# A change to a kernel

A Trainium2 kernel in raw Bass. Each change is traced through the code before it is run; then its result is given, and at the end why.

## The inputs

From the reference program:

~~~python
D_MODEL = 1024
BATCH = 1
SEQ = 256
DEPTH = 4
N_MIXERS = 3
HEAD_DIM = 64
N_HEADS = 12
MIX_WIDTH = N_HEADS * HEAD_DIM
N_MEM = 256
N_MEM_HEADS = 4
MEM_WIDTH = N_MEM_HEADS * HEAD_DIM
ROPE_DIM = HEAD_DIM // 4
ROPE_THETA = 500000.0
POS_OFFSET_RANGE = 8192
IDX_HEADS = 8
IDX_DIM = 64
TOPK_MAX = 256
QBLOCK_A = 64
DIL_PAIRS = ((128, 1), (512, 4), (2048, 16))
B_GROUP_HEADS = 4
B_V_DIM = MIX_WIDTH // B_GROUP_HEADS
MOBA_BLOCK = 256
MOBA_TOPK = 3
QBLOCK_C = 16
D_FF = -(-8 * D_MODEL // (3 * 256)) * 256
ALPHA = (2 * DEPTH) ** 0.25
BETA = (8 * DEPTH) ** -0.25
LN_EPS = 1e-5
WIDTH_A = 3 * MIX_WIDTH + IDX_HEADS * IDX_DIM + IDX_HEADS + IDX_DIM + MEM_WIDTH
WIDTH_BC = 3 * MIX_WIDTH + MEM_WIDTH
DEPTH_2 = 2
RW_HEADS = 8
RW_HEAD = 64
RW_DIM = RW_HEADS * RW_HEAD
RW_LORA_W = 64
RW_LORA_A = 64
RW_LORA_G = 128
RW_SPLITS = [RW_DIM, 2 * RW_DIM, 3 * RW_DIM, 3 * RW_DIM + RW_LORA_W,
             3 * RW_DIM + RW_LORA_W + RW_LORA_A]
SG_GROUPS = 4
SG_CHUNK = 128
def setup_inputs(seed=0):
    out = dict(first_inputs(seed))
    for name, value in second_inputs(seed + 1).items():
        if name != "x":
            out[name + "_2"] = value
    return out
def setup_inputs(seed=0):
    import zlib
    import numpy as np
    out = dict(_drawn_inputs(seed))
    spreads = {}
    factors = {'mem_ln_g': 8.0,
     'mem_ln_b': 5.239,
     'idx_kn_g': 6.04,
     'idx_kn_b': 8.0,
     'rw_w2_2': 8.0,
     'rw_a0_2': 2.786,
     'rw_k_k_2': 6.945,
     'rw_k_a_2': 4.851,
     'rw_gn_g_2': 8.0,
     'rw_gn_b_2': 8.0,
     'sg_ln_g_2': 8.0,
     'sg_ln_b_2': 8.0,
     'mla_q_norm_2': 8.0,
     'mla_kv_norm_2': 8.0,
     'moe_b_group_2': 8.0,
     'moe_b_expert_2': 8.0}
    for name, (base, spread) in spreads.items():
        noise = np.random.default_rng([zlib.crc32(name.encode()), seed]).standard_normal(out[name].shape)
        drawn = base * np.exp(spread * noise) if base else spread * noise
        out[name] = jnp.asarray(drawn.astype(out[name].dtype))
    for name, factor in factors.items():
        out[name] = (out[name] * factor).astype(out[name].dtype)
    return out
~~~

## The kernel

This version passes the check below. Parts that the changes do not touch are left out, as marked.

~~~python
import math
from contextlib import ExitStack, contextmanager
import numpy as np
import concourse.bass as bass
from concourse import mybir
ALU = mybir.AluOpType
ACT = mybir.ActivationFunctionType
AX = mybir.AxisListType
F32 = mybir.dt.float32
I32 = mybir.dt.int32
U32 = mybir.dt.uint32
P = 128
D = 1024
SEQ = 256
NT = SEQ // P
# ... lines 16 to 45 left out
GROUPS, PER_GROUP = 4, 8
EXPERTS = GROUPS * PER_GROUP
MOE_FF = 512
TOGETHER = 4
ROUNDS = EXPERTS // TOGETHER
PIECES = 6 * TOGETHER
PLACES = P // TOGETHER
COLUMNS = EXPERTS
# ... lines 54 to 58 left out
def expert_slots(first, layer):
# ... lines 60 to 72 left out
    last = ring_first + [s for s in cycle[:rest - whole] if s not in ring_first]
    places = once + cycle * (whole // len(cycle)) + last
    taken, earlier = {}, []
# ... lines 76 to 97 left out
CONST_PARTS = [("ident", P), ("causal", NT * SEQ), ("dilated", 3 * NT * SEQ), ("inv_freq", ROPE_HALF),
               ("rw_masks", 2 * P), ("rw_compact", 4 * RW_CHUNK), ("rw_levels", 6 * RW_CHUNK), ("rw_turned", RW_CHUNK), ("rw_eye", RW_CHUNK),
               ("rw_chunk", 2), ("sg_mask", P),
               ("rope2_cos", NT * 16), ("rope2_sin", NT * 16), ("numbers", EXPERTS), ("places", PLACES), ("one", P),
               ("earlier", P), ("all", P)]
# ... lines 103 to 106 left out
ROUTER_PARTS = ("numbers", "places", "one", "earlier", "all")
ROUTER_CONST = 640
def router_const(name):
    lo = ROUTER_CONST + CONST_AT[name][0] - CONST_AT["numbers"][0]
    return slice(lo, lo + CONST_AT[name][1])
def mixer_const(name):
    lo = CONST_AT[name][0] - CONST_AT["rw_masks"][0]
    return slice(lo, lo + CONST_AT[name][1])
def shape_constants():
    c = np.zeros((P, CONST_WIDTH), np.float32)
    def put(name, a):
        at, n = CONST_AT[name]
# ... lines 119 to 143 left out
    put("numbers", np.tile(np.arange(EXPERTS), (P, 1)))
    put("places", np.tile(np.arange(PLACES), (P, 1)))
    put("one", np.broadcast_to(row == 0, (P, P)))
    put("earlier", row < col)
    put("all", np.ones((P, P)))
    return c
class Tally:
    def __init__(self, sem, ahead=0):
        self.sem = sem
        self.n = -ahead
        self.turn = None
    def skip(self, k=1):
        self.n += k
    def next(self, k=1):
        self.n += k
        return self.value()
    def due(self):
        self.n += 1
        return self.turn is not None or self.n > 0
    def value(self):
        if self.turn is None:
            return self.n
        i, per = self.turn
        assert self.n > 0
        return i * per + self.n
@contextmanager
def rounds(eng, count, per):
    first = {t: t.n for t in per}
# ... lines 172 to 181 left out
def build(nc, A, out):
    ctx = ExitStack()
    with ctx:
        def sem(name):
            return ctx.enter_context(nc.semaphore(name))
        def psum(name, banks):
            return ctx.enter_context(nc.psum_tensor(name, [P, banks, 512], F32))
        ring = ctx.enter_context(nc.sbuf_tensor("ring", [P, RING, SLOT], F32))
# ... lines 190 to 199 left out
        def at(offset, *dims):
            n = math.prod(dims)
            assert offset + n <= ARENA, (offset, dims)
            v = arena[:, offset:offset + n]
            if len(dims) == 1:
                return v
            names = "abcde"[:len(dims)]
            return v.rearrange(f"p ({' '.join(names)}) -> p {' '.join(names)}",
                               **dict(zip(names, dims)))
# ... lines 209 to 211 left out
        PROJ = 6144
# ... lines 213 to 254 left out
        def row_sums(kind):
            if kind == LATENT:
                more = late_row_sums.rearrange("p a b n -> p (a b) n")
                places = [mla_row_sums[:, n, :] for n in range(8)] + [more[:, n, :] for n in range(4)]
                return [places[3 * u:3 * u + 3] for u in range(4)]
# ... lines 260 to 271 left out
        GATE = PROJ
        gates = at(GATE, NT, COLUMNS)
        logits36 = at(GATE + 80, NT, GROUPS + EXPERTS)
        picked = at(GATE + 160, NT, GROUPS, PER_GROUP)
        group_hot = at(GATE + 224, NT, GROUPS)
        group8 = at(GATE + 240, NT, 8)
        top8 = at(GATE + 256, NT, 8)
        router = at(GATE + 272, NT, 16)
        hot = at(GATE + 304, NT, EXPERTS)
        numbers = at(GATE + 368, EXPERTS)
        chosen = at(GATE + 400, NT, COLUMNS)
# ... lines 283 to 289 stand in the diff
        pair_h = at(PAIR + 1536, MOE_FF)
        pair_hT = at(PAIR + 2048, 4, P)
        spreadT = at(PAIR + 2560, NT, P)
        pair_y = at(PAIR + 2816, D)
        gathering = at(PAIR + 3840, NT, P)
        gated = at(PAIR + 4096, NT, P)
        moe_sum = at(2048, NT, D)
        moe_x = at(PAIR + 4352, NT, 2, 4, P)
# ... lines 298 to 357 left out
        lin = psum("lin", 4)
        trp = psum("trp", 2)
        sco = psum("sco", 2)
        slot_full = [sem(f"slot_full{s}") for s in range(X_PLACE + 1)]
        slots_used = sem("slots_used")
        x_loaded, second_tile_loaded, input_loaded = sem("x_loaded"), sem("second_tile_loaded"), sem("input_loaded")
        proj_done = sem("proj_done")
        tr_full, tr_done = sem("tr_full"), sem("tr_done")
# ... lines 366 to 385 left out
        selected, selection_used = sem("selected"), sem("selection_used")
        x_ordered = sem("x_ordered")
        first_half_loaded = sem("first_half_loaded")
        pair_out, combined, y_added = sem("pair_out"), sem("combined"), sem("y_added")
# ... lines 390 to 398 left out
        vec_for_pe, vec_for_act = sem("vec_for_pe"), sem("vec_for_act")
# ... lines 400 to 413 left out
        dve_step = sem("dve_step")
# ... lines 415 to 431 left out
        def logit_columns(t, causal_pair):
            lo = t * (P if causal_pair else SEQ)
            return slice(lo, lo + (P * (t + 1) if causal_pair else SEQ))
        def turned_columns(k, causal_pair):
            return slice(k * SEQ, 384 if causal_pair and k else k * SEQ + SEQ)
# ... lines 437 to 440 left out
        def unit_columns(t, g=None):
            n = P * (t + 1)
            lo = 3 * P * t
            return slice(lo, lo + 3 * n) if g is None else slice(lo + n * g, lo + n * g + n)
        def product_banks(u):
            if u % 2 == 0:
                a, b, c, d = sco[:, 0, :], trp[:, 0, :], trp[:, 1, :], sco[:, 1, :]
# ... lines 448 to 451 left out
        out_banks = {1: trp[:, 0, :], 6: trp[:, 1, :], 5: sco[:, 0, :], 2: lin[:, 0, :], 3: lin[:, 1, :], 7: lin[:, 2, :], 4: lin[:, 3, :]}
# ... lines 453 to 461 left out
        def _(sp):
# ... lines 463 to 521 left out
            def load_moe(layer):
# ... lines 523 to 538 left out
                slots, earlier = expert_slots(place[0], layer)
# ... lines 540 to 548 left out
                for m, src in enumerate(sources()):
                    s = slots[m]
                    if earlier[m] is not None:
                        sp.wait_ge(slots_used, before + earlier[m] + 1)
# ... lines 553 to 684 left out
        def _(pe):
# ... lines 686 to 701 left out
            t_selected, t_out = Tally(selected), Tally(pair_out)
            t_gm = Tally(gm_done, ahead=2)
            t_vec, t_act = Tally(vec_for_pe), Tally(act_for_pe)
# ... lines 705 to 715 left out
            def mm(o, lhsT, rhs, start=True, stop=True, one_group=True):
                return nc.tensor.matmul(o, lhsT, rhs, start=start, stop=stop, skip_group_check=not one_group)
# ... lines 718 to 859 left out
            def transposes(pieces, free_slots=0):
# ... lines 861 to 864 left out
                for j, src in enumerate(pieces):
                    ins = nc.tensor.transpose(trp[0:src.free_size(), b, j * P:(j + 1) * P], src, ident[:, :])
                    if j == len(pieces) - 1:
                        ins.then_inc(tr_full, 1)
# ... lines 869 to 977 left out
            def first_block_pairs(kind, proj):
                def qk(qb, kb):
                    return [[(qkT[64 * e:64 * e + 64, qb, :], qkT[64 * e:64 * e + 64, kb, :])] for e in range(2)]
                def columns_of(source, lo):
                    return [[source[:, k, lo + 64 * e:lo + 64 * e + 64] for k in range(NT)] for e in range(2)]
# ... lines 983 to 1136 left out
            def mixer_ab():
# ... lines 1138 to 1150 left out
                pe.wait_ge(vec_for_pe, t_vec.next())
# ... lines 1152 to 1163 left out
                pe.wait_ge(vec_for_pe, t_vec.next())
# ... lines 1165 to 1169 left out
                for t, banks in ((0, lin[:, 2:4, :]), (1, trp[:, :, :])):
                    mm(banks[:, 0, :], loraT[0:64, t, 0, :], ring[0:64, lora, 0:512])
                    mm(banks[:, 1, :], loraT[64:128, t, 0, :], ring[64:128, lora, 0:512]).then_inc(pe_for_vec, 1)
# ... lines 1173 to 1192 left out
                pe.wait_ge(vec_for_pe, t_vec.next())
# ... lines 1194 to 1197 left out
                pe.wait_ge(vec_for_pe, t_vec.next())
# ... lines 1199 to 1204 left out
                def columns(t, pair):
# ... lines 1206 to 1270 left out
                for t in range(NT):
                    pe.wait_ge(z_done, t + 1)
                    for pair in range(PAIRS):
                        for o in range(2):
                            for e in range(2):
                                h = 2 * pair + o
                                last = mm(lin[parts[e], o, columns(t, pair)], rw_XT[parts[e], t, h, :], rw_Z[parts[e], t, head(h)],
                                          start=t + pair == 0, stop=t == NT - 1 and pair == PAIRS - 1)
                last.then_inc(sa_full, 1)
                def own_values(t, e):
                    for pair in range(PAIRS):
                        for o in range(2):
                            h = 2 * pair + o
                            mm(lin[parts[o], 2 + e, columns(t, pair)], p_ab[parts[e], t, 512 + 64 * h:576 + 64 * h],
# ... lines 1285 to 1287 left out
                for t in range(NT):
                    for pair in range(PAIRS):
                        for o in range(2):
                            for e in range(2):
                                h = 2 * pair + o
                                last = mm(sco[parts[o], e, columns(t, pair)], rw_kk[parts[e], t, head(h)], rw_XT[parts[e], t, h, :])
                last.then_inc(wt_full, 1)
                own_values(0, 1)
                for t in range(NT):
                    for e in range(2):
                        n = 2 * t + e
                        if n:
                            pe.wait_ge(state_done, n)
                            pe.wait_ge(wt_done, t + 1)
                            for pair in range(PAIRS):
                                for o in range(2):
                                    last = mm(lin[parts[e], o, columns(t, pair)], rw_WT[parts[o], t, P * pair + 64 * e:P * pair + 64 * e + 64],
                                              rw_state[parts[o], pair, :], start=False, stop=pair == PAIRS - 1, one_group=False)
# ... lines 1306 to 1308 left out
                            for pair in range(PAIRS):
                                for o in range(2):
                                    last = mm(sco[parts[e], o, columns(t, pair)], rwT[t][parts[o], pair, 1, parts[e]], rw_state[parts[o], pair, :])
                            last.then_inc(rs_full, 1)
                        pe.wait_ge(sa_done, n + 1)
                        if n < 3:
                            for pair in range(PAIRS):
                                for o in range(2):
                                    h = 2 * pair + o
                                    last = mm(lin[parts[o], 2 + e, columns(t, pair)], rw_b[parts[e], t, head(h)], rw_SA[parts[e], o, head(pair)],
                                              start=False, stop=pair == PAIRS - 1, one_group=False)
                            last.then_inc(state_full, 1)
                        for pair in range(PAIRS):
                            for o in range(2):
                                h = 2 * pair + o
                                last = mm(trp[parts[e], t, head(h)], rw_G[parts[e], t, h, 1, :], rw_SA[parts[e], o, head(pair)],
# ... lines 1325 to 1355 left out
            def mla():
# ... lines 1357 to 1379 left out
                pe.wait_ge(vec_for_pe, t_vec.next())
# ... lines 1381 to 1401 left out
                pe.wait_ge(vec_for_pe, t_vec.next())
# ... lines 1403 to 1408 left out
                for b in range(MLA_HEADS // 2):
                    both = [slice(64 * e, 64 * e + 64) for e in range(2)]
# ... lines 1411 to 1462 left out
            def next_values():
                even_lin()
                o, w = half_bank()
                for ins in memory_values(o, w):
                    yield
# ... lines 1468 to 1474 stand in the diff
                await_transposes()
                s = slot(5)
# ... lines 1477 to 1481 left out
                for t in range(NT):
# ... lines 1483 to 1487 left out
                    for k in range(KD):
                        if t == 1 and k == 4:
# ... lines 1490 to 1503 stand in the diff
                t_columns.skip(tr_items[0])
                expert_rows = [slice(n * PLACES, (n + 1) * PLACES) for n in range(TOGETHER)]
# ... lines 1506 to 1521 left out
                def expert_parts(k):
                    parts = []
                    for _ in range(TOGETHER):
                        s = next(next_slot)
# ... lines 1526 to 1539 stand in the diff
                        if n == 0:
                            pe.wait_ge(first_half_loaded, 16 * TOGETHER * (layer + 1))
                        else:
# ... lines 1543 to 1560 left out
                def combine_half(n):
                    if n == 0:
                        pe.wait_ge(y_added, t_y.n)
                    for t in (1, 0):
                        mm(lin[:, 2 * (1 - t) + n, :], spreadT[:, t, :], pair_y[:, n * 512:(n + 1) * 512]).then_inc(combined, 1)
                def combine(t):
                    for n in range(2):
# ... lines 1568 to 1580 stand in the diff
                            for k in range(4):
                                for r, wk in zip(expert_rows, parts):
                                    last = mm(sco[r, gate_or_up, :], rowsT[:, 4 * half + k, r], wk[:, k, :],
                                              start=half + k == 0, stop=half == 1 and k == 3)
# ... lines 1585 to 1590 left out
                    for half in range(2):
                        every_second = pair_h[:, half * 256:(half + 1) * 256].rearrange("p (f k) -> p k f", k=2)
                        for f in range(2):
                            b = 2 * half + f
                            last = nc.tensor.transpose(trp[:, banks[0], b * P:(b + 1) * P], every_second[:, f, :], ident[:, :])
                    last.then_inc(tr_full, 1)
# ... lines 1597 to 1600 left out
                    pe.wait_ge(selected, t_selected.next())
                    for t in range(NT):
                        last = nc.tensor.transpose(trp[:, banks[1], t * P:(t + 1) * P], gated[:, t, :], ident[:, :])
                    last.then_inc(tr_full, 1)
# ... lines 1605 to 1610 left out
                    for half in range(2):
                        if i == ROUNDS - 1 and half == 1:
# ... lines 1613 to 1615 left out
                        for f in range(2):
                            for n in range(2):
                                for r, wd in zip(expert_rows, parts):
                                    last = mm(lin[r, n, :], pair_hT[:, 2 * half + f, r], wd[:, f, n * 512:(n + 1) * 512],
                                              start=half + f == 0, stop=half + f == 2)
                                    if f + n == 2:
                                        last.then_inc(slots_used, 1)
                                    elif half + f + n == 0 and r == expert_rows[0]:
                                        last.then_inc(selection_used, 1)
# ... lines 1625 to 1631 stand in the diff
                tr_items[0] += 4 * ROUNDS
                t_tr.skip(4 * ROUNDS)
                pe.wait_ge(pair_out, t_out.next())
                t_loaded, t_hidden, t_added = Tally(rest_loaded[layer]), Tally(rest_hidden[layer]), Tally(rest_added[layer])
                with pe.If(overflow):
                    pe.wait_ge(y_added, t_y.n + 2)
                    with rounds(pe, EXPERTS, {t_loaded: 96, t_hidden: 4, t_added: 1}):
# ... lines 1639 to 1664 left out
            for layer in range(FIRST_LAYERS):
# ... lines 1666 to 1719 left out
                def index_scores():
# ... lines 1721 to 1723 left out
                    for t in range(NT):
                        for h in range(0, IDX_HEADS, 4):
                            for step in range(2):
                                for o in range(2):
# ... lines 1728 to 1730 left out
                                    r = slice(64 * o, 64 * o + 64)
# ... lines 1732 to 1821 left out
        def _(act):
            used = Tally(slots_used)
            t_tr, t_smax, t_pt, t_pv = Tally(tr_full), Tally(smax_done), Tally(pt_full), Tally(pv_full)
            t_dots, t_added = Tally(dots_full), Tally(score_added, ahead=2)
            t_first, t_complete = Tally(first_products), Tally(unit_complete)
            t_vec, t_pe = Tally(vec_for_act), Tally(pe_for_act)
# ... lines 1828 to 1844 left out
            def evacuate_transposes(dst, rows=P, scale=1.0):
                b = tr_items[0] % 2
                tr_items[0] += 1
                act.wait_ge(tr_full, t_tr.next())
# ... lines 1849 to 1855 left out
            def columns(dstT):
                for t in range(NT):
                    tile_columns(dstT, t)
            def attend_pairs(kinds, between=None):
# ... lines 1860 to 1872 left out
                def turned(i, e):
# ... lines 1874 to 1878 left out
                    nc.scalar.activation(pair_PT[j % 2][:, e, 0:n], trp[:, e, 0:n], ACT.Copy).then_inc(pair_PT_done, 1)
# ... lines 1880 to 1895 left out
            def unit_turns(u):
                if u:
                    act.wait_ge(unit_summed, u)
                for e in range(2):
                    act.wait_ge(unit_turned, 2 * u + e + 1)
                    nc.scalar.activation(unit_PT[:, e, 0:384], trp[:, e, 0:384], ACT.Copy).then_inc(unit_PT_done, 1)
# ... lines 1902 to 1936 left out
            def mixer_ab():
# ... lines 1938 to 1961 left out
                act.wait_ge(vec_for_act, t_vec.next())
# ... lines 1963 to 1968 left out
                def sigmoids(t):
                    act.wait_ge(vec_for_act, t_vec.next())
# ... lines 1971 to 2089 left out
            def moe(layer):
# ... lines 2091 to 2095 left out
                for t in range(NT):
                    act.wait_ge(vec_for_act, t_vec.next())
# ... lines 2098 to 2101 left out
                banks = [tr_items[0] % 2, 1 - tr_items[0] % 2]
                def gathered():
                    for half in range(2):
                        act.wait_ge(tr_full, t_tr.next())
# ... lines 2106 to 2113 left out
                for i in range(ROUNDS):
# ... lines 2115 to 2118 left out
                    act.wait_ge(slots_used, used.next(2 * TOGETHER))
# ... lines 2120 to 2123 left out
                    act.wait_ge(tr_full, t_tr.next())
                    nc.scalar.activation(pair_hT.rearrange("p a b -> p (a b)"), trp[:, banks[0], :], ACT.Copy).then_inc(tr_done, 1)
                    act.wait_ge(tr_full, t_tr.next())
                    nc.scalar.activation(spreadT.rearrange("p a b -> p (a b)"), trp[:, banks[1], 0:NT * P], ACT.Copy).then_inc(tr_done, 1)
                    if i + 1 < ROUNDS:
                        gathered()
                    if i == ROUNDS - 1:
                        act.wait_ge(lin_full, t_lin.next())
                        nc.scalar.activation(pair_y[:, 0:512], lin[:, 0, :], ACT.Copy).then_inc(pair_out, 1)
                        act.wait_ge(slots_used, used.next(2 * TOGETHER))
                        nc.scalar.activation(pair_y[:, 512:D], lin[:, 1, :], ACT.Copy).then_inc(pair_out, 1)
                        break
                    act.wait_ge(slots_used, used.next(2 * TOGETHER))
# ... lines 2137 to 2142 left out
                with act.If(overflow):
                    with rounds(act, EXPERTS, {t_gate_up: 4}):
# ... lines 2145 to 2147 left out
            columns(xT)
            for layer in range(FIRST_LAYERS):
# ... lines 2150 to 2154 left out
                if layer == 0:
# ... lines 2156 to 2159 left out
                    act.wait_ge(vec_for_act, t_vec.next())
# ... lines 2161 to 2221 left out
                columns(xT)
            for layer in range(SECOND_LAYERS):
# ... lines 2224 to 2229 left out
                if layer == 0:
                    used.skip(1)
                    columns(second_memT)
# ... lines 2233 to 2236 left out
                if layer + 1 < SECOND_LAYERS:
# ... lines 2238 to 2240 left out
                    columns(xT)
# ... lines 2242 to 2244 left out
        def _(pool):
# ... lines 2246 to 2256 left out
            def settle(ins):
                ins.then_inc(pool_step, 1)
                pool.wait_ge(pool_step, t_step.next())
# ... lines 2260 to 2266 left out
            def add_bonus(t):
                v = p_ab[:, t, 1024:1536].rearrange("p (h d) -> p h d", h=RW_HEADS)
                bonus = rw_bonus[:, t, :].unsqueeze(2).to_broadcast([P, RW_HEADS, 64])
# ... lines 2270 to 2314 left out
        def _(dve):
# ... lines 2316 to 2323 left out
            t_first, t_middle, t_unit_silu = Tally(first_copied), Tally(middle_products), Tally(unit_silu_done)
            t_complete, t_tokens, t_used_sums = Tally(unit_complete), Tally(tokens_summed), Tally(rows_sums_used)
            t_root = Tally(root_done)
# ... lines 2327 to 2333 stand in the diff
            ring_fill = [0] * RING
            place = [0]
            def passed(n, loads=1):
# ... lines 2337 to 2374 left out
            def add_and_normalise(alpha):
# ... lines 2376 to 2382 left out
                for h in range(2):
                    half = x[:, 1, 512 * h:512 * h + 512]
                    dve.wait_ge(slots_used, complete - 2 + 2 * h)
                    ins = V.scalar_tensor_tensor(half, half, alpha, lin[:, 2 + h, :], ALU.mult, ALU.add)
# ... lines 2387 to 2392 left out
                    last = V.bn_stats(bn[:, 1, h * 6:h * 6 + 6], half)
# ... lines 2394 to 2396 left out
            def rotate(heads, cos, sin, half, scratch=rope_tmp, dst=None):
                dst = heads if dst is None else dst
                n = heads.shape[1]
                a, b = heads[:, :, 0:half], heads[:, :, half:2 * half]
                c = cos.unsqueeze(1).to_broadcast([P, n, half])
                s = sin.unsqueeze(1).to_broadcast([P, n, half])
                tmp = [scratch[:, j, 0:n * half].rearrange("p (n f) -> p n f", n=n) for j in range(4)]
# ... lines 2404 to 2408 left out
                V.tensor_tensor(dst[:, :, 0:half], tmp[0], tmp[1], ALU.subtract)
                return V.tensor_tensor(dst[:, :, half:2 * half], tmp[2], tmp[3], ALU.add)
            def mask_units(masks):
                n = 0
                for u in range(2):
# ... lines 2414 to 2424 left out
                    V.tensor_reduce(unit_max[:, u, :, :].rearrange("p e t -> p (e t)"), unit_maxes.rearrange("p g x -> p x g"), AX.X, ALU.min).then_inc(unit_maxima, 1)
# ... lines 2426 to 2437 left out
            def store_unit(u, banks):
                flat = banks.rearrange("p a b -> p (a b)")
# ... lines 2440 to 2442 left out
                V.tensor_tensor(mixT[:, 3 * u:3 * u + 3, :], flat[:, 0:3 * SEQ].rearrange("p (j q) -> p j q", j=3),
                                unit_rinv.unsqueeze(1).to_broadcast([P, 3, SEQ]), ALU.mult).then_inc(unit_stored, 1)
                dve.wait_ge(unit_stored, u + 1)
            def attend_pairs(masks, blocks, between=None):
                base, count = pairs_done[0], len(masks)
                pairs_done[0] += count
                def maxima(i):
# ... lines 2450 to 2453 left out
                    for e in range(2):
                        if mask is None:
                            ins = V.tensor_reduce(pair_max[:, j % 3, e, :], logit_bank(j, e).rearrange("p (t k) -> p t k", t=NT), AX.X, ALU.max,
# ... lines 2457 to 2481 left out
            def cross_attention():
                def maxima(h):
                    dve.wait_ge(logit_full, t_logit.next())
                    V.tensor_reduce(negmax[:, h % 2, :], sco[:, h % 2, :].rearrange("p (t k) -> p t k", t=NT), AX.X, ALU.max, negate=True).then_inc(smax_done, 1)
# ... lines 2486 to 2515 left out
            def select_keys():
                for t in range(NT):
# ... lines 2518 to 2522 left out
                    V.tensor_scalar(dsa_mask[:, t, :], idx_score[:, t, :], TAKEN, 1.0, ALU.is_equal, ALU.subtract).then_inc(dve_step, 1)
# ... lines 2524 to 2549 left out
            def sum_rows(base, u):
# ... lines 2551 to 2553 left out
                sum_weights([matrix], *[[late_sums[:, u % 3, i, :].unsqueeze(1)] for i in range(2)],
                            [kept_sums[:, u % FFN_HELD, :].unsqueeze(1)]).then_inc(rows_summed, 1)
# ... lines 2556 to 2575 left out
            def ffn():
                base = place[0]
                sum_tokens()
                for u in range(FFN_UNITS):
# ... lines 2580 to 2589 left out
                    V.tensor_tensor(unit_parts[:, 0:2, :, :], unit_common.unsqueeze(1).to_broadcast([P, 2, 2, P]), c, ALU.add).then_inc(dve_step, 1)
# ... lines 2591 to 2608 left out
            def add_products_and_normalise(alpha, out_first=out_first, out_third=out_third):
# ... lines 2610 to 2614 left out
                def half(t, h):
# ... lines 2616 to 2650 left out
            def centre_and_scale(v, sq, n, eps):
                m = v.shape[1]
                s = stat8[:, 0, 0:m]
                V.tensor_reduce(s, v, AX.X, ALU.add).then_inc(dve_step, 1)
# ... lines 2655 to 2661 left out
                V.tensor_reduce(s, sq, AX.X, ALU.add).then_inc(dve_step, 1)
# ... lines 2663 to 2667 left out
            def mixer_ab():
                def settle(ins):
                    ins.then_inc(dve_step, 1)
                    dve.wait_ge(dve_step, t_step.next())
# ... lines 2672 to 2694 left out
                V.tensor_tensor(ws, ws, ring[:, sg, 1540:1540 + P].unsqueeze(1).to_broadcast([P, SG_GROUPS, P]), ALU.mult).then_inc(vec_for_pe, 1)
# ... lines 2696 to 2703 left out
                ins.then_inc(vec_for_pe, 1)
# ... lines 2705 to 2716 left out
                for t in range(NT):
                    for g in range(SG_GROUPS):
                        c = slice(P * g, P * g + P)
# ... lines 2720 to 2724 left out
                for t, banks in ((0, lin[:, 2:4, :]), (1, trp[:, :, :])):
                    dve.wait_ge(pe_for_vec, t_pe.next())
                    V.tensor_tensor(rw_rate[t], banks[:, 0, :], w0, ALU.add)
                    V.tensor_tensor(rw_gain[t], banks[:, 1, :], a0, ALU.add).then_inc(vec_for_act, 1)
                dve.wait_ge(pe_for_vec, t_pe.next())
                V.tensor_copy(rw_g, sco[:, :, :])
                for t in range(NT):
                    dve.wait_ge(act_for_vec, t_act.next())
                    V.tensor_scalar(rw_rate[t], rw_rate[t], -math.exp(-0.5), None, ALU.mult).then_inc(vec_for_pe, 1)
# ... lines 2734 to 2738 left out
                settle(V.tensor_reduce(stat8.rearrange("p t h -> p (t h)"), rw_square.rearrange("p t (h d) -> p (t h) d", h=RW_HEADS), AX.X, ALU.add))
# ... lines 2740 to 2750 left out
                def bonuses(t):
# ... lines 2752 to 2754 left out
                    settle(V.tensor_reduce(rw_bonus[:, t, :], heads(rw_tmp), AX.X, ALU.add))
# ... lines 2756 to 2775 left out
                def mask(name, level=0):
                    lo = mixer_const(name).start + RW_CHUNK * level
                    return ring[:, const, lo:lo + RW_CHUNK].unsqueeze(1).to_broadcast([P, RW_HEADS, RW_CHUNK])
                def mask_products(t, u):
                    dve.wait_ge(gm_full, 2 * t + u + 1)
                    compact = ring[:, const, mixer_const("rw_compact")].unsqueeze(1).to_broadcast([P, 2, 4 * RW_CHUNK])
# ... lines 2782 to 2821 left out
                def update_state(t, e):
# ... lines 2823 to 2828 left out
                    V.tensor_tensor(rw_state, own, rw_decay[:, t, :, e].unsqueeze(2).to_broadcast([P, 4, 64]), ALU.mult).then_inc(state_done, 1)
                    dve.wait_ge(state_done, n + 1)
                def read_output(t):
                    dve.wait_ge(y_full, t + 1)
                    dve.wait_ge(rs_done, 2 * t + 1)
                    V.tensor_tensor(rw_y[t], trp[:, t, :], rw_rS[:, t, :], ALU.add).then_inc(y_read, 1)
                    dve.wait_ge(y_read, t + 1)
                def finish(t):
                    y = heads(rw_y[t])
                    s = stat8[:, t, :]
                    settle(V.tensor_reduce(s, y, AX.X, ALU.add))
# ... lines 2840 to 2844 left out
                    settle(V.tensor_reduce(s, heads(rw_pexc), AX.X, ALU.add))
# ... lines 2846 to 2870 left out
            def mla():
# ... lines 2872 to 2881 left out
                V.tensor_reduce(squares, mla_tmp, AX.X, ALU.add).then_inc(dve_step, 1)
# ... lines 2883 to 2889 left out
                ins.then_inc(vec_for_pe, 1)
                cos, sin = [rope2[:, 32 * n:32 * n + 32].rearrange("p (t f) -> p t f", t=NT) for n in range(2)]
                dve.wait_ge(proj_done, t_proj.next())
                for t in range(NT):
                    key = mla_p[:, t, 512:544].unsqueeze(1)
                    rotate(key, cos[:, t, :], sin[:, t, :], 16, mla_tmp).then_inc(dve_step, 1)
                    dve.wait_ge(dve_step, t_step.next())
                    V.tensor_copy(mla_kpe[:, t, :, :], key.to_broadcast([P, 4, 32]))
# ... lines 2898 to 2905 left out
                ins.then_inc(vec_for_pe, 1)
                t_proj.skip(2 + 2 + 2)
                attend_pairs([causal] * (MLA_HEADS // 2), range(KD))
            def route(layer):
# ... lines 2910 to 2914 left out
                V.memset(group8, MASKED)
                V.memset(router, 0.0)
                V.tensor_copy(numbers, ring[:, s, router_const("numbers")])
# ... lines 2918 to 2924 stand in the diff
                    settle(V.tensor_copy(logits36[:, t, :], sco[:, t, 0:36]))
                    settle(V.max(top8[:, t, :], group8[:, t, :]))
                    V.tensor_scalar(router[:, t, 8:9], top8[:, t, 0:1], -1.0, None, ALU.mult)
                    settle(V.max_index(ints[:, 8 * t:8 * t + 8], top8[:, t, :], group8[:, t, :]))
                    settle(V.tensor_copy(router[:, t, 0:1], ints[:, 8 * t:8 * t + 1]))
                    settle(V.tensor_scalar(group_hot[:, t, :], numbers[:, 0:GROUPS], router[:, t, 0:1], 1.0, ALU.is_equal, ALU.subtract))
                    settle(V.scalar_tensor_tensor(picked[:, t, :, :], spread(group_hot[:, t, :], PER_GROUP), -MASKED,
                                                  logits36[:, t, GROUPS:36].rearrange("p (g e) -> p g e", g=GROUPS), ALU.mult, ALU.add))
                    experts = picked[:, t, :, :].rearrange("p g e -> p (g e)")
                    settle(V.max(top8[:, t, :], experts))
                    V.tensor_tensor(router[:, t, 10:11], top8[:, t, 1:2], top8[:, t, 0:1], ALU.subtract).then_inc(vec_for_act, 1)
# ... lines 2936 to 2943 stand in the diff
                for t in tiles:
                    ins = V.scalar_tensor_tensor(norm[:, t, :], e2[:, t, :], 1.0, total[:, t, :], ALU.add, ALU.mult)
                ins.then_inc(dve_step, 1)
# ... lines 2947 to 2950 left out
                dve.wait_ge(dve_step, t_step.next())
                for t in tiles:
                    ins = V.tensor_tensor(second[:, t, :], first[:, t, :], e2[:, t, :], ALU.mult)
# ... lines 2954 to 2963 stand in the diff
                    V.tensor_scalar(hot[:, t, :], numbers, router[:, t, 0:1], first[:, t, :], ALU.is_equal, ALU.mult)
                    ins = V.tensor_scalar(gates[:, t, 0:EXPERTS], numbers, router[:, t, 1:2], second[:, t, :], ALU.is_equal, ALU.mult)
                ins.then_inc(dve_step, 1)
                dve.wait_ge(dve_step, t_step.next())
                for t in range(NT):
# ... lines 2969 to 2994 stand in the diff
                slots = expert_slots(place[0], layer)[0]
                for i in range(ROUNDS):
                    if i == 1 and values_ahead(layer):
                        used.skip(len(EARLY_MEMORY))
                    dve.wait_ge(silu_done, t_silu.next())
                    dve.wait_ge(slots_used, used.next(4 * TOGETHER))
                    V.tensor_tensor(pair_h, pair_silu, sco[:, 1, :], ALU.mult).then_inc(h_done, 1)
                    used.skip(2 * TOGETHER)
                    if i:
                        add_combined()
                    if i == 0:
                        dve.wait_ge(overflow_known, layer + 1)
# ... lines 3007 to 3014 stand in the diff
                        ring_fill[s] += 16
                place[0] += len(slots)
                def half_added(t, h):
                    dve.wait_ge(combined, t_combined.next())
                    dve.wait_ge(y_added, t_y.next())
                    half = moe_sum[:, t, h * 512:(h + 1) * 512]
                    V.tensor_tensor(half, half, lin[:, 2 * (1 - t) + h, :], ALU.add).then_inc(y_added, 1)
# ... lines 3022 to 3025 left out
                    half_added(t, 0)
                t_rest_silu, t_output, t_added = Tally(rest_silu[layer]), Tally(rest_output[layer]), Tally(rest_added[layer])
# ... lines 3028 to 3034 stand in the diff
                            dve.wait_ge(rest_silu[layer], t_rest_silu.next())
                            V.tensor_tensor(rest_hT[:, f, :], rest_silu_g, sco[:, 0, SEQ:2 * SEQ], ALU.mult).then_inc(rest_hidden[layer], 1)
                        dve.wait_ge(rest_output[layer], t_output.next())
                        dve.wait_ge(rest_added[layer], t_added.next())
                        for t in range(NT):
                            ins = V.scalar_tensor_tensor(moe_sum[:, t, :], lin[:, 2 * t:2 * t + 2, :].rearrange("p a b -> p (a b)"),
                                                         late_gates[:, t, bass.ds(i, 1)], moe_sum[:, t, :], ALU.mult, ALU.add)
# ... lines 3042 to 3110 left out
            for layer in range(FIRST_LAYERS):
# ... lines 3112 to 3124 left out
                if kind == 0:
# ... lines 3126 to 3129 left out
                    for t in range(NT):
# ... lines 3131 to 3141 left out
                        rotate(ki.unsqueeze(1), rope_cos[:, t, :], rope_sin[:, t, :], ROPE_HALF).then_inc(dve_step, 1)
# ... lines 3143 to 3219 left out
~~~

## The check

Each version is built for the chip and then run in the instruction-level simulator with its race detector on. The run must end, and the outputs must be finite and agree with the reference within bounds. A version can fail by a data race, a semaphore race, a deadlock, NaN or inf, wrong values, a read of memory that it has not written, or a refusal by the build. The simulator fills memory that was never written with NaN and refuses most reads of bytes that still belong to an earlier tile.

## Change 1, to the kernel above

~~~diff
--- before.py
+++ after.py
@@ -283,7 +283,7 @@
         place_of = at(GATE + 480, NT, COLUMNS)
         late_gates = at(GATE + 560, NT, EXPERTS)
         most = at(GATE + 624, 8)
-        places = at(GATE + 640, PLACES)
+        places = at(GATE + 640, TOGETHER, PLACES)
         PAIR = GATE + 768
         rowsT = at(PAIR, KD, P)
         pair_silu = at(PAIR + 1024, MOE_FF)
@@ -1468,7 +1468,7 @@
                 ins.then_inc(slots_used, 1)
                 yield
             def busy_work():
-                for n in range(4 + 2 + 2):
+                for n in range(4 + 2 + 1):
                     mm(lin[:, 0, :], ident[:, :], causal[:, :, :].rearrange("p t k -> p (t k)"))
                     yield
             def moe(layer):
@@ -1490,14 +1490,16 @@
                             await_transposes()
                         mm(o, xT[:, k, t * P:(t + 1) * P], w[:, k, :], start=k == 0, stop=False)
                     mm(o, ring[:, s, router_const("one")], ring[:, s, 512:548], start=False).then_inc(pe_for_vec, 1)
+                earlier, every = ring[:, s, router_const("earlier")], ring[:, s, router_const("all")]
+                first_places, second_places, counts = [sco[:, 0, 64 * n:64 * n + COLUMNS] for n in range(3)]
+                pe.wait_ge(vec_for_pe, t_vec.next())
+                mm(first_places, earlier, chosen[:, 0, :])
+                mm(second_places, every, chosen[:, 0, :], stop=False, one_group=False)
+                mm(counts, every, chosen[:, 0, :], stop=False, one_group=False)
                 values(6 if values_ahead(layer) else 2)
                 pe.wait_ge(vec_for_pe, t_vec.next())
-                earlier, every = ring[:, s, router_const("earlier")], ring[:, s, router_const("all")]
-                mm(sco[:, 1, 0:COLUMNS], earlier, chosen[:, 0, :])
-                mm(sco[:, 1, 64:64 + COLUMNS], every, chosen[:, 0, :], stop=False)
-                mm(sco[:, 1, 64:64 + COLUMNS], earlier, chosen[:, 1, :], start=False)
-                mm(sco[:, 1, 128:128 + COLUMNS], every, chosen[:, 0, :], stop=False)
-                mm(sco[:, 1, 128:128 + COLUMNS], every, chosen[:, 1, :], start=False).then_inc(slots_used, 1)
+                mm(second_places, earlier, chosen[:, 1, :], start=False, one_group=False)
+                mm(counts, every, chosen[:, 1, :], start=False, one_group=False).then_inc(slots_used, 1)
                 values(9)
                 banks = [tr_items[0] % 2, 1 - tr_items[0] % 2]
                 t_columns = Tally(tr_done)
@@ -1526,14 +1528,12 @@
                         pe.wait_ge(slot_full[s], full[s].next(16))
                         parts.append(slot_rows(s).rearrange("p (k n) -> p k n", k=k))
                     return parts
-                def gather():
-                    pe.wait_ge(selected, t_selected.next())
-                    for half in range(2):
-                        for k in range(4):
-                            for t in range(NT):
-                                last = mm(trp[:, banks[half], k * P:(k + 1) * P], moe_x[:, t, half, k, :], gathering[:, t, :],
-                                          start=t == 0, stop=t == NT - 1)
-                        last.then_inc(tr_full, 1)
+                def gather(half):
+                    for k in range(4):
+                        for t in range(NT):
+                            last = mm(trp[:, banks[half], k * P:(k + 1) * P], moe_x[:, t, half, k, :], gathering[:, t, :],
+                                      start=t == 0, stop=t == NT - 1)
+                    last.then_inc(tr_full, 1)
                 def last_outputs():
                     last_slots = [next(next_slot) for _ in range(TOGETHER)]
                     for n in range(2):
@@ -1568,13 +1568,15 @@
                         last = mm(lin[:, 2 * (1 - t) + n, :], spreadT[:, t, :], pair_y[:, n * 512:(n + 1) * 512])
                     last.then_inc(combined, 1)
                 pe.wait_ge(x_ordered, layer + 1)
-                gather()
+                pe.wait_ge(selected, t_selected.next())
                 t_y.skip(NT)
                 for i in range(ROUNDS):
                     if i == 1 and values_ahead(layer):
                         early_memory()
                     for gate_or_up in range(2):
                         for half in range(2):
+                            if i + gate_or_up == 0:
+                                gather(half)
                             if gate_or_up == 0:
                                 pe.wait_ge(tr_done, t_columns.next())
                             parts = expert_parts(4)
@@ -1625,7 +1627,9 @@
                         if half == 0:
                             pe.wait_ge(tr_done, t_columns.next())
                             if i + 1 < ROUNDS:
-                                gather()
+                                pe.wait_ge(selected, t_selected.next())
+                                for columns in range(2):
+                                    gather(columns)
                     if i == 0:
                         pe.wait_ge(overflow_known, layer + 1)
                         overflow = pe.value_load(ints[0:1, 16 + layer:17 + layer], min_val=0, max_val=1)
@@ -2327,7 +2331,7 @@
             t_gm, t_gm_done = Tally(gm_full), Tally(gm_done)
             t_y = Tally(y_added)
             t_taken = Tally(y_taken)
-            t_combined, t_selection = Tally(combined), Tally(selection_used)
+            t_combined, t_selection, t_selected = Tally(combined), Tally(selection_used), Tally(selected)
             root_items = [0]
             pairs_done = [0]
             V = nc.vector
@@ -2918,7 +2922,7 @@
                 def settle(ins):
                     ins.then_inc(dve_step, 1)
                     dve.wait_ge(dve_step, t_step.next())
-                settle(V.tensor_copy(places, ring[:, s, router_const("places")]))
+                settle(V.tensor_scalar(places, ring[:, s, router_const("places")].unsqueeze(1).to_broadcast([P, TOGETHER, PLACES]), 1.0, None, ALU.add))
                 for t in range(NT):
                     dve.wait_ge(pe_for_vec, t_pe.next())
                     V.tensor_copy(group8[:, t, 0:GROUPS], sco[:, t, 0:GROUPS])
@@ -2936,8 +2940,8 @@
                     settle(V.max_index(ints[:, 8 * t:8 * t + 8], top8[:, t, :], experts))
                     settle(V.tensor_copy(router[:, t, 0:2], ints[:, 8 * t:8 * t + 2]))
                     settle(V.tensor_scalar(chosen[:, t, 0:EXPERTS], numbers, router[:, t, 0:1], None, ALU.is_equal))
-                    ins = V.scalar_tensor_tensor(chosen[:, t, 0:EXPERTS], numbers, router[:, t, 1:2], chosen[:, t, 0:EXPERTS], ALU.is_equal, ALU.add)
-                ins.then_inc(vec_for_pe, 1)
+                    V.scalar_tensor_tensor(chosen[:, t, 0:EXPERTS], numbers, router[:, t, 1:2], chosen[:, t, 0:EXPERTS],
+                                           ALU.is_equal, ALU.add).then_inc(vec_for_pe, 1)
                 tiles = range(NT)
                 dve.wait_ge(act_for_vec, t_act.next())
                 e2, total, norm, first, second = [router[:, :, c:c + 1] for c in (11, 9, 12, 13, 14)]
@@ -2954,10 +2958,8 @@
                 ins.then_inc(dve_step, 1)
                 dve.wait_ge(dve_step, t_step.next())
                 dve.wait_ge(slots_used, places_known)
-                V.tensor_reduce(most[:, 0:1], sco[:, 1, 128:128 + EXPERTS], AX.X, ALU.max)
-                for t in range(NT):
-                    ins = V.tensor_copy(place_of[:, t, :], sco[:, 1, 64 * t:64 * t + COLUMNS])
-                settle(ins)
+                numbered = sco[:, 0, 0:128].rearrange("p (t n) -> p t n", t=NT)[:, :, 0:COLUMNS]
+                settle(V.scalar_tensor_tensor(place_of, numbered, 1.0, chosen, ALU.add, ALU.mult))
             def gate_columns():
                 first, second = [router[:, :, c:c + 1] for c in (13, 14)]
                 for t in range(NT):
@@ -2969,26 +2971,34 @@
                     ins = V.tensor_tensor(gates[:, t, 0:EXPERTS], gates[:, t, 0:EXPERTS], hot[:, t, :], ALU.add)
                 ins.then_inc(dve_step, 1)
                 dve.wait_ge(dve_step, t_step.next())
+            def settle(ins):
+                ins.then_inc(dve_step, 1)
+                dve.wait_ge(dve_step, t_step.next())
             def check_overflow(layer):
+                settle(V.tensor_reduce(most[:, 0:1], sco[:, 0, 128:128 + EXPERTS], AX.X, ALU.max))
                 V.tensor_scalar(ints[0:1, 16 + layer:17 + layer], most[0:1, 0:1], float(PLACES), None, ALU.is_gt).then_inc(overflow_known, 1)
             def moe(layer):
                 route(layer)
-                def select(first, dst, weight):
-                    for t in range(NT):
-                        for j in range(TOGETHER):
-                            column = slice(first + j, first + j + 1)
-                            ins = V.tensor_scalar(dst[:, t, PLACES * j:PLACES * j + PLACES], places, place_of[:, t, column],
-                                                  weight[:, t, column], ALU.is_equal, ALU.mult)
-                    ins.then_inc(selected, 1)
+                def by_expert(v):
+                    return v.rearrange("p t (j q) -> p t j q", j=TOGETHER)
+                def columns_of(v, first):
+                    return v[:, :, first:first + TOGETHER].unsqueeze(3).to_broadcast([P, NT, TOGETHER, PLACES])
+                def select(first):
+                    V.tensor_tensor(by_expert(gathering), places.unsqueeze(1).to_broadcast([P, NT, TOGETHER, PLACES]),
+                                    columns_of(place_of, first), ALU.is_equal).then_inc(selected, 1)
+                    dve.wait_ge(selected, t_selected.next())
+                def weigh(first):
+                    V.tensor_tensor(by_expert(gated), by_expert(gathering), columns_of(gates, first), ALU.mult).then_inc(selected, 1)
+                    t_selected.skip(1)
                 def add_combined():
                     for t in (1, 0):
                         dve.wait_ge(combined, t_combined.next())
                         dve.wait_ge(y_added, t_y.next())
                         V.tensor_tensor(moe_sum[:, t, :], moe_sum[:, t, :], lin[:, 2 * (1 - t):2 * (1 - t) + 2, :].rearrange("p a b -> p (a b)"),
                                         ALU.add).then_inc(y_added, 1)
-                select(0, gathering, chosen)
+                select(0)
                 gate_columns()
-                select(0, gated, gates)
+                weigh(0)
                 check_overflow(layer)
                 for t in (1, 0):
                     V.tensor_scalar(moe_sum[:, t, :], x[:, t, :], ALPHA_2, None, ALU.mult).then_inc(y_added, 1)
@@ -3007,8 +3017,8 @@
                         overflow = dve.value_load(ints[0:1, 16 + layer:17 + layer], min_val=0, max_val=1)
                     if i + 1 < ROUNDS:
                         dve.wait_ge(selection_used, t_selection.next())
-                        select((i + 1) * TOGETHER, gathering, chosen)
-                        select((i + 1) * TOGETHER, gated, gates)
+                        select((i + 1) * TOGETHER)
+                        weigh((i + 1) * TOGETHER)
                 t_selection.skip(1)
                 for s in slots:
                     if s < RING:
@@ -3028,7 +3038,7 @@
                 with dve.If(overflow):
                     dve.wait_ge(y_added, t_y.n + 2)
                     for t in range(NT):
-                        ins = V.scalar_tensor_tensor(late_gates[:, t, :], place_of[:, t, 0:EXPERTS], float(PLACES), gates[:, t, 0:EXPERTS], ALU.is_ge, ALU.mult)
+                        ins = V.scalar_tensor_tensor(late_gates[:, t, :], place_of[:, t, 0:EXPERTS], float(PLACES + 1), gates[:, t, 0:EXPERTS], ALU.is_ge, ALU.mult)
                     ins.then_inc(rest_added[layer], 1)
                     with rounds(dve, EXPERTS, {t_rest_silu: 4, t_output: 1, t_added: 1}) as i:
                         for f in range(4):
~~~

### Trace

1. The diff in order.
 - `places` grows from PLACES=32 to TOGETHER*PLACES=128 columns at GATE+640.
 - `busy_work` yields 7 times instead of 8.
 - The rank and count matmuls move from `sco` bank 1 to bank 0 (columns 0, 64, 128) and split over two `vec_for_pe` waits.
 - `gather` takes a half. Its `selected` wait moves to the callers, and the first gathers go inside round 0.
 - DVE gets a `t_selected` tally, and `places` becomes places+1.
 - `chosen` increments `vec_for_pe` once per tile.
 - `place_of` becomes (rank+1)*chosen, and the maximum moves into `check_overflow`.
 - `select` splits into `select` and `weigh`. The `late_gates` threshold becomes PLACES+1.

2. `places` space: GATE+640 to GATE+768 is exactly 128 columns, and `PAIR = GATE + 768`. `most` ends at GATE+632. There is no overlap. The write is a `tensor_scalar` with one broadcast SBUF source plus 1.0, and it is settled before use.

3. `busy_work` with 7 items: does `values(...)` run out? The definition of `values` is left out, so nothing can be fixed on it. The dropped item only writes filler to `lin` bank 0 and increments nothing.

4. `vec_for_pe` counts. DVE increments after `chosen` of tile 0 and after tile 1, so 2 per layer. PE calls `t_vec.next()` twice. These are equal. The first wait covers `chosen[:, 0, :]`, and the second covers `chosen[:, 1, :]`.

5. Can the first trio of matmuls hit `sco` bank 0 while DVE uses it? DVE has read tile 0's logits with `group8` from `sco[:, 0, 0:GROUPS]` and the settled `logits36[:, 0, :]` copy before its first increment. After that it reads `sco[:, 1, ...]` for tile 1. The banks differ, so the early trio is clear of the logit reads.

6. Written bits of bank 0. `mm` defaults to start=True, and every region covers 128 partitions.
 - `first_places` (0:32) clears the bank, writes, and sets its bits.
 - `second_places` (64:96) with start=True clears the bank, writes E·c0, and sets bits 64:96.
 - `counts` (128:160) with start=True clears the bank again, bits 64:96 included, and sets 128:160.
 - After the second wait, `second_places` with start=False finds bits 64:96 clear. The Trainium skill's PSUM page says such a matmul overwrites, and that a first matmul clears the whole 2 KiB bank over its quadrants.
 - The result is only the rank inside tile 1, without tile 0's counts.
 - `counts` still has its own bits, so it adds correctly.

 `one_group=False` passes `skip_group_check=True`, so the group check is off. The old code completed one group before opening the next.

7. Effect of step 6 with numbers: an expert has 5 tokens in tile 0 and 4 in tile 1. Tile 1's places come out 0..3 instead of 5..8. After the +1, two tokens share a column of `gathering`, and the gather matmul over both tiles adds their rows. Those expert outputs are wrong but finite.

8. `place_of`: `numbered` is bank 0, columns 0:128, viewed as [P,2,64] and cut to 32. It is one PSUM input, with `chosen` from SBUF, which is legal. The read follows `dve.wait_ge(slots_used, places_known)`, and PE's last `counts` matmul carries that increment. Unchosen experts give 0, and places+1 runs 1..32, so `is_equal` rejects them. For late gates, rank+1 >= 33 equals rank >= 32.

9. `selected` counts: `select(0)` raises it to 1 and DVE waits for 1. `weigh(0)` raises it to 2 and the tally skips. Round 1 gives 3 and 4. PE takes 1 for the gather, 2 for `gated`, then 3 and 4. The counts agree. `weigh` reads `gathering` after the wait, and `gates` after the settle in `gate_columns`. The next `select` waits for `selection_used`, which a down-projection matmul increments after both readers.

10. Gathers in round 0: half 0 raises `tr_full`, and PE then waits `tr_done` before its gate products. Half 1 follows the half-0 products and uses the other `trp` bank. ACT's `gathered()` needs nothing from the later half to finish the first. No cycle appears.

11. The moved maximum: `settle(V.tensor_reduce(most[:, 0:1], sco[:, 0, 128:128 + EXPERTS], ...))` now runs in `check_overflow`, after `select(0)`, `gate_columns()` and `weigh(0)`. What holds PE off bank 0 until then? PE's path is:
 - `pe.wait_ge(selected, t_selected.next())`, met by `select(0)` alone;
 - `gather(0)`;
 - `tr_done` from ACT, which itself waits on `tr_full`;
 - `slot_full` for the weights;
 - `mm(sco[r, gate_or_up, :], ...)` with gate_or_up=0.

 That last write fills all 512 columns of bank 0 on rows 0:32, 32:64, 64:96 and 96:128, and so covers 128:160.

12. Is there an indirect order for step 11? PE takes `selected`=2 only for the `gated` transposes, after gate and up. `overflow_known` is awaited at the end of round 0. ACT's `vec_for_act` waits date from `route`. The loads of round 0's gate weights wait at most on PE's `slots_used`. None of these orders the first gate product after the maximum. In the old code the reduce of bank 1 preceded `select(0)` on DVE, so the first `selected` covered it. Now a TensorE write and a VectorE read of the same bank, quadrants and bytes have no edge. The PSUM page calls such an overlap a collision.

13. Weighing: step 11 is unordered in every layer and on every schedule, and it occurs in round 0, before any output exists. Step 6 certainly gives wrong ranks too, but finite values are only compared at the end. The race detector should stop first on the `sco[:, 0, 128:160]` read against the gate products. Wrong values are the second candidate.

Verdict before the run: it fails with a data race (chance of passing: 3 in 100).

### Result

The version failed with a data race.

~~~text
PsumBankConflict: PSUM bank conflict (core 0): PE WRITE(sco) and the earlier DVE READ(sco) both use PSUM bank 6, partitions 0-31, and nothing orders them: the earlier instruction is DVE instruction #1865 and engine PE is only synchronized with DVE instructions through #1857.
Prior Instruction I-17107 : DVE TensorReduce out=[dt.float32@arena_set+6768:[[25600, 128], [1, 1]]] in=[dt.float32@sco_set+128:[[1024, 128], [1, 32]]] op=AluOpType.max axis=AxisListType.X  update:S[dve_step]++1
Current Instruction I-8199 :  PE Matmult wait:S[slot_full15]>=16 out=[dt.float32@sco_set:[[1024, 32], [1, 512]]] in=[dt.float32@arena_set+13312:[[25600, 128], [1, 512]], dt.float32@arena_set+6912:[[25600, 128], [1, 32]]] start_tensor_calc=True stop_tensor_calc=False tile_size=(128, 32) tile_position=(0, 0) 
~~~

## Trying a fix

Step 11: DVE #1865 is the `most` reduce of `sco` columns 128:160, PE's Matmult the first gate product; PE knows DVE only through #1857. The reduce must precede `select(0)`. Step 6 is a second fault: later `start=True` matmuls clear open sums' bits; only `first_places` may start.

~~~diff
--- before.py
+++ after.py
@@ -1495,6 +1495,6 @@
                 pe.wait_ge(vec_for_pe, t_vec.next())
                 mm(first_places, earlier, chosen[:, 0, :])
-                mm(second_places, every, chosen[:, 0, :], stop=False, one_group=False)
-                mm(counts, every, chosen[:, 0, :], stop=False, one_group=False)
+                mm(second_places, every, chosen[:, 0, :], start=False, stop=False, one_group=False)
+                mm(counts, every, chosen[:, 0, :], start=False, stop=False, one_group=False)
                 values(6 if values_ahead(layer) else 2)
                 pe.wait_ge(vec_for_pe, t_vec.next())
@@ -2959,4 +2959,5 @@
                 dve.wait_ge(dve_step, t_step.next())
                 dve.wait_ge(slots_used, places_known)
+                V.tensor_reduce(most[:, 0:1], sco[:, 0, 128:128 + EXPERTS], AX.X, ALU.max)
                 numbered = sco[:, 0, 0:128].rearrange("p (t n) -> p t n", t=NT)[:, :, 0:COLUMNS]
                 settle(V.scalar_tensor_tensor(place_of, numbered, 1.0, chosen, ALU.add, ALU.mult))
@@ -2976,5 +2977,4 @@
                 dve.wait_ge(dve_step, t_step.next())
             def check_overflow(layer):
-                settle(V.tensor_reduce(most[:, 0:1], sco[:, 0, 128:128 + EXPERTS], AX.X, ALU.max))
                 V.tensor_scalar(ints[0:1, 16 + layer:17 + layer], most[0:1, 0:1], float(PLACES), None, ALU.is_gt).then_inc(overflow_known, 1)
             def moe(layer):
~~~

The reduce now precedes the settled `place_of`, so `selected` covers it before any gate product. The bank's bits are cleared once by `first_places`; the other two regions are overwritten, then added to. No cross-engine count changes, and the local `dve_step` pair leaves together. The main risk is a left-out `values` piece that writes `sco` bank 0 between the two halves, or a further fault in the reordered gathers. Chance of passing: 86 in 100.

The patched version passed the check.

The pass confirms the two changes together (the start flags and the moved reduce), neither alone, and the patched version was not run on a chip. It cures the race, giving up the late maximum. Two phrases overreach. "The reduce must precede `select(0)`": a PE wait on `overflow_known` before the first gate product would also order it. "Only `first_places` may start": `second_places` may start too, since `first_places` is complete; `counts` may not. The `values` risk rested on left-out lines.

## Why change 1 failed

The deciding rule is in the message and in the Trainium skill's PSUM page: two engines that use one bank and quadrant must be ordered. A semaphore orders only what stands before its increment, and the change put the reduce after the `selected` that PE takes. The passing kernel reduced bank 1 before `select(0)`, so `selected` covered it. The page says that a collision gives wrong read data. A chip would be harmed where the accesses overlap, and a gate write landing first would also replace the counts.

The trace in hindsight. The forecast before the run was right. Steps 11 and 12 decided it, with only `selected`=1 between the engines. Step 3 rested on the left-out `values`. Step 6's second fault was not reported because the race stopped the run before the outputs were compared. By the PSUM page it is real. The patched version lacks it: `first_places` alone starts, and the later matmuls of the other two regions use start=False. The result settles step 12's question about an indirect order: there is none.

To carry over. When a PSUM read moves later on its engine, past a semaphore increment that used to cover it, find the next use of its bank and quadrant by another engine and check that a chain of waits still orders it after the read.
